# Tidying pass over the hybrid gMLP/short-conv streaming kernel: scratch-memory names, semaphore declarations and line layout

A Trainium2 kernel in raw Bass, reviewed for correctness before it was run.

## The reference

~~~python
import jax, jax.numpy as jnp
from jax import lax
import numpy as np
D_MODEL = 1024
BATCH = 1
SEQ = 512
DEPTH = 1
DEC_BATCH = 1
DEC_SEQ = 32
PAST_LEN = 256
CHUNK = 64
GMLP_CHUNK = 128
GMLP_GROUPS = 8
WIDTH_A = D_MODEL
GMLP_HEAD = WIDTH_A // GMLP_GROUPS
WIDTH_B = D_MODEL
CONV_WIDTH = 3
D_FF = ((8 * D_MODEL // 3 + 255) // 256) * 256
EPS = 1e-6
SPLITS = (WIDTH_A, WIDTH_A, WIDTH_B, WIDTH_B, WIDTH_B, D_MODEL, D_MODEL)
IN_COLS = sum(SPLITS)
SPLIT_IDX = tuple(int(i) for i in np.cumsum(SPLITS)[:-1])
kernel_name = "hybrid_gmlp_shortconv_streaming_step"
def rmsnorm(x, g):
    xf = x.astype(jnp.float32)
    r = lax.rsqrt(jnp.mean(xf * xf, axis=-1, keepdims=True) + EPS)
    return (xf * r).astype(x.dtype) * g
def layernorm(x, g, b):
    xf = x.astype(jnp.float32)
    mu = jnp.mean(xf, axis=-1, keepdims=True)
    var = jnp.mean(jnp.square(xf - mu), axis=-1, keepdims=True)
    return ((xf - mu) * lax.rsqrt(var + EPS)).astype(x.dtype) * g + b
def spatial_gate(v, w_s, b_s):
    bsz, L, _ = v.shape
    n_chunks = -(-L // GMLP_CHUNK)
    pad = n_chunks * GMLP_CHUNK - L
    vp = jnp.pad(v, ((0, 0), (0, pad), (0, 0)))
    vr = vp.reshape(bsz, n_chunks, GMLP_CHUNK, GMLP_GROUPS, GMLP_HEAD)
    mask = jnp.tril(jnp.ones((GMLP_CHUNK, GMLP_CHUNK), dtype=bool))
    ws = jnp.where(mask[None], w_s, jnp.zeros_like(w_s))
    out = jnp.einsum('gij,bcjgd->bcigd', ws, vr) + b_s.T[None, None, :, :, None]
    return out.reshape(bsz, n_chunks * GMLP_CHUNK, WIDTH_A)[:, :L]
def mixer(xn, conv_prev, w_in, ln_g, ln_b, w_s, b_s, conv_w, w_pa, w_pb, w_o):
    z = xn @ w_in
    u_a, v_a, bg, cg, hh, ga, gb = jnp.split(z, SPLIT_IDX, axis=-1)
    u = jax.nn.gelu(u_a, approximate=False)
    v = layernorm(jax.nn.gelu(v_a, approximate=False), ln_g, ln_b)
    a = u * spatial_gate(v, w_s, b_s)
    L = xn.shape[1]
    xc = jnp.concatenate([conv_prev, cg * hh], axis=1)
    conv = conv_w[0] * xc[:, :L] + conv_w[1] * xc[:, 1:L + 1] + conv_w[2] * xc[:, 2:]
    bconv = bg * conv
    m = jax.nn.sigmoid(ga) * (a @ w_pa) + jax.nn.sigmoid(gb) * (bconv @ w_pb)
    return m @ w_o, xc[:, -(CONV_WIDTH - 1):], v
def swiglu(x, w_gate, w_up, w_down):
    return (jax.nn.silu(x @ w_gate) * (x @ w_up)) @ w_down
def trunk(x, conv_states, norm_mix, w_in, ln_g, ln_b, w_s, b_s, conv_w,
          w_pa, w_pb, w_o, norm_ffn, w_gate, w_up, w_down, norm_final):
    new_conv, new_v = [], []
    for l in range(DEPTH):
        mo, c_new, v_rows = mixer(rmsnorm(x, norm_mix[l]), conv_states[l], w_in[l], ln_g[l], ln_b[l],
                                  w_s[l], b_s[l], conv_w[l], w_pa[l], w_pb[l], w_o[l])
        x = x + mo
        x = x + swiglu(rmsnorm(x, norm_ffn[l]), w_gate[l], w_up[l], w_down[l])
        new_conv.append(c_new)
        new_v.append(v_rows)
    return rmsnorm(x, norm_final), jnp.stack(new_conv), jnp.stack(new_v)
def setup_inputs(seed: int = 0) -> dict:
    key = jax.random.key(seed)
    ks = jax.random.split(key, 20)
    f32 = jnp.float32
    def nrm(k, shape, scale):
        return jax.random.normal(k, shape, f32) * scale
    return {
        "x_prompt": nrm(ks[0], (BATCH, SEQ, D_MODEL), 1.0),
        "x_sample": nrm(ks[1], (DEC_BATCH, DEC_SEQ, D_MODEL), 1.0),
        "state_conv": nrm(ks[2], (DEPTH, DEC_BATCH, CONV_WIDTH - 1, WIDTH_B), 1.0),
        "norm_mix": 1.0 + nrm(ks[3], (DEPTH, D_MODEL), 0.02),
        "w_in": nrm(ks[4], (DEPTH, D_MODEL, IN_COLS), D_MODEL ** -0.5),
        "gmlp_ln_g": 1.0 + nrm(ks[5], (DEPTH, WIDTH_A), 0.02),
        "gmlp_ln_b": nrm(ks[6], (DEPTH, WIDTH_A), 0.02),
        "w_s": nrm(ks[7], (DEPTH, GMLP_GROUPS, GMLP_CHUNK, GMLP_CHUNK), GMLP_CHUNK ** -0.5),
        "b_s": 1.0 + nrm(ks[8], (DEPTH, GMLP_GROUPS, GMLP_CHUNK), 0.02),
        "conv_w": nrm(ks[9], (DEPTH, CONV_WIDTH, WIDTH_B), CONV_WIDTH ** -0.5),
        "w_pa": nrm(ks[10], (DEPTH, WIDTH_A, D_MODEL), WIDTH_A ** -0.5),
        "w_pb": nrm(ks[11], (DEPTH, WIDTH_B, D_MODEL), WIDTH_B ** -0.5),
        "w_o": nrm(ks[12], (DEPTH, D_MODEL, D_MODEL), 0.5 * D_MODEL ** -0.5),
        "norm_ffn": 1.0 + nrm(ks[13], (DEPTH, D_MODEL), 0.02),
        "w_gate": nrm(ks[14], (DEPTH, D_MODEL, D_FF), D_MODEL ** -0.5),
        "w_up": nrm(ks[15], (DEPTH, D_MODEL, D_FF), D_MODEL ** -0.5),
        "w_down": nrm(ks[16], (DEPTH, D_FF, D_MODEL), 0.5 * D_FF ** -0.5),
        "norm_final": 1.0 + nrm(ks[17], (D_MODEL,), 0.02),
    }
def reference(x_prompt, x_sample, state_conv, norm_mix, w_in, gmlp_ln_g, gmlp_ln_b, w_s, b_s,
              conv_w, w_pa, w_pb, w_o, norm_ffn, w_gate, w_up, w_down, norm_final):
    params = (norm_mix, w_in, gmlp_ln_g, gmlp_ln_b, w_s, b_s, conv_w,
              w_pa, w_pb, w_o, norm_ffn, w_gate, w_up, w_down, norm_final)
    zero_conv = jnp.zeros((DEPTH, x_prompt.shape[0], CONV_WIDTH - 1, WIDTH_B), dtype=x_prompt.dtype)
    y_prompt, new_conv_prompt, _ = trunk(x_prompt, zero_conv, *params)
    y_sample, new_conv_sample, new_gmlp_v_sample = trunk(x_sample, state_conv, *params)
    return (y_prompt, y_sample, new_conv_prompt, new_conv_sample, new_gmlp_v_sample)
_drawn_inputs = setup_inputs
def setup_inputs(seed=0):
    import zlib
    import numpy as np
    out = dict(_drawn_inputs(seed))
    spreads = {}
    factors = {'gmlp_ln_g': 20.011,
     'gmlp_ln_b': 20.207,
     'b_s': 21.651,
     'norm_ffn': 6.997,
     'norm_final': 23.437,
     'state_conv': 3.262}
    for name, (base, spread) in spreads.items():
        noise = np.random.default_rng([zlib.crc32(name.encode()), seed]).standard_normal(out[name].shape)
        drawn = base * np.exp(spread * noise) if base else spread * noise
        out[name] = __import__('jax').numpy.asarray(drawn.astype(out[name].dtype))
    for name, factor in factors.items():
        out[name] = (out[name] * factor).astype(out[name].dtype)
    return out
~~~

## The kernel before

This version passed the check below.

Parts that the change does not touch are left out, as marked.

~~~python
from contextlib import ExitStack
import concourse.bass as bass
from concourse import mybir
F32 = mybir.dt.float32
F32R = mybir.dt.float32r
ALU = mybir.AluOpType
ACT = mybir.ActivationFunctionType
P = 128
EPS = 1e-6
PHASES = {
    "v": (1, 4, 2),
    "mix": (4, 4, 2),
    "merge_a": (4, 2, 2),
    "merge_b": (4, 2, 2),
    "out": (2, 2, 2),
    "ffn_1": (6, 2, 2),
    "down_1": (4, 2, 1),
    "ffn_2": (5, 2, 2),
    "down_2": (4, 2, 1),
}
class Phase:
    def __init__(self, name, unit0, tile0, taken):
# ... lines 23 to 26 left out
    def in_iter(self, pair, units):
        return sum(2 for s in range(units) if self.per_unit == 2 or s % 2 == pair)
    def unit(self, j, s):
        return self.unit0 + s + self.units * j
    def loads(self, j, s):
# ... lines 32 to 39 left out
def make_phases():
    unit, tile, taken, made = 0, 0, [0, 0], {}
    for name in PHASES:
        ph = made[name] = Phase(name, unit, tile, tuple(taken))
        unit += ph.iters * ph.units
        tile += ph.iters * ph.units * ph.per_unit
        for p in range(2):
            taken[p] += ph.in_iter(p, ph.units) * ph.iters
    return made
def trunk_kernel(nc, x_prompt, x_sample, state_conv, norm_mix, w_in, ln_g, ln_b, w_s, b_s, conv_w,
                 w_pa, w_pb, w_o, norm_ffn, w_gate, w_up, w_down, norm_final,
                 y_prompt, y_sample, conv_prompt, conv_sample, v_sample):
    D = w_in.shape[1]
    NP, NS = x_prompt.shape[1], x_sample.shape[1]
    N = NP + NS
    HALF = N // 2
    KD = D // P
    NF = w_gate.shape[2] // P
    NF1 = 2 * PHASES["ffn_1"][0]
    NF2 = NF - NF1
    CH = NP // P
    ROWS = [P] * CH + [NS]
    UNIT = KD * 2 * P
    XC = N + 4
    CV = XC - 2
    POOL_V = 4
    ACT_Y = (1, 3)
    H1P = NP - HALF
    ph = make_phases()
    ctx = ExitStack()
    with ctx:
        start = (nc.sbuf_base + 63) // 64 * 64
        place = [start]
        def sb(name, shape, dt=F32, at=None):
            size = 4
            for n in shape[1:]:
                size *= n
            off = place[0] if at is None else at
            t = nc.alloc_sbuf_tensor_at(name, shape, dt, offset=off)
            if at is None:
                place[0] = off + (size + 31) // 32 * 32
            return t, off
        w_raw, _ = sb("w_raw", [P, 2, UNIT])
        w_hi, _ = sb("w_hi", [P, 2, UNIT], F32R)
        w_lo, _ = sb("w_lo", [P, 2, UNIT], F32R)
        act_hi, hi_at = sb("act_hi", [P, 3 * KD, N], F32R)
        act_lo, lo_at = sb("act_lo", [P, 3 * KD, N], F32R)
        XN, A0, B0, M0, H0 = 0, KD, 2 * KD, KD, KD
        resid, resid_at = sb("resid", [P, KD, N])
        tok, tok_at = sb("tok", [P, CH + 1, D])
        wsbs, wsbs_at = sb("wsbs", [P, 2, D])
        mixbuf, mixbuf_at = sb("mixbuf", [P, XC + 4 + (CH + 1) * P + P])
        ident, _ = sb("ident", [P, P])
        ones, _ = sb("ones", [P, P])
        rows48, _ = sb("rows48", [6 * KD, P])
        cols48, _ = sb("cols48", [P, 6 * KD])
        g1_cols, _ = sb("g1_cols", [P, KD])
        r_x, _ = sb("r_x", [P, N])
        r_x2, _ = sb("r_x2", [P, N])
        states, _ = sb("states", [P, 4, KD])
        states_out, _ = sb("states_out", [4 * KD, P])
        stats, _ = sb("stats", [P, CH + 1, 2, 6])
        meanvar, _ = sb("meanvar", [P, CH + 1, 2])
        sumsq, _ = sb("sumsq", [P, CH + 1])
        msq, _ = sb("msq", [P, CH + 1])
        root, _ = sb("root", [P, CH + 1])
        rstd, _ = sb("rstd", [P, CH + 1])
        newton, _ = sb("newton", [P, CH + 1])
        assert place[0] <= nc.sbuf_usable_end
        g1_rows, _ = sb("g1_rows", [KD, P], at=hi_at + A0 * N * 4)
        lng_all, _ = sb("lng_all", [P, D], at=hi_at + A0 * N * 4 + 4 * D)
        lnb_all, _ = sb("lnb_all", [P, D], at=hi_at + A0 * N * 4 + 8 * D)
        ws_in, _ = sb("ws_in", [P, KD, P], at=hi_at + A0 * N * 4 + 12 * D)
        r_diag_x, _ = sb("r_diag_x", [P, CH + 1, P], at=lo_at + A0 * N * 4)
        junk, _ = sb("junk", [P, D], at=lo_at + A0 * N * 4 + 8 * D)
        gelu_v, _ = sb("gelu_v", [P, 2, N], at=lo_at + A0 * N * 4 + 12 * D)
        gf_all, _ = sb("gf_all", [P, D], at=hi_at + (A0 + NF1) * N * 4)
        c_sb, _ = sb("c_sb", [P, 2, N], at=resid_at)
        u_sb, _ = sb("u_sb", [P, 2, N], at=resid_at + 8 * N)
        prod, _ = sb("prod", [P, N], at=resid_at + 16 * N)
        conv, _ = sb("conv", [P, 2, CV], at=resid_at + 20 * N)
        assert 20 * N + 8 * CV <= KD * N * 4
        m_a, _ = sb("m_a", [P, KD, N], at=tok_at)
        sq_sum, _ = sb("sq_sum", [P, N], at=tok_at)
        sq_one, _ = sb("sq_one", [P, N], at=tok_at + 4 * N)
        r_all, _ = sb("r_all", [P, N], at=tok_at + 8 * N)
        gate_sb, _ = sb("gate_sb", [P, 2, N], at=tok_at + 12 * N)
        up_sb, _ = sb("up_sb", [P, N], at=tok_at + 20 * N)
        r_diag, _ = sb("r_diag", [P, CH + 1, P], at=tok_at + 24 * N)
        ws_t, _ = sb("ws_t", [P, KD, P], at=wsbs_at)
        bs_all, _ = sb("bs_all", [P, KD, P], at=wsbs_at + 4 * D)
        y_sq, _ = sb("y_sq", [P, 2, N], at=wsbs_at)
        y_sum, _ = sb("y_sum", [P, N], at=wsbs_at + 8 * N)
        assert 12 * N <= 8 * D
        xc, _ = sb("xc", [P, XC], at=mixbuf_at)
        v_stage, _ = sb("v_stage", [P, CH + 1, P], at=mixbuf_at + 4 * (XC + 4))
        ws_stage, _ = sb("ws_stage", [P, P], at=mixbuf_at + 4 * (XC + 4 + (CH + 1) * P))
        sig, _ = sb("sig", [P, 2, N], at=mixbuf_at)
        x_last, _ = sb("x_last", [P, 2, N], at=mixbuf_at)
        ps_main = ctx.enter_context(nc.psum_tensor("ps_main", [P, 2, 2, 512], F32))
        ps_t = ctx.enter_context(nc.psum_tensor("ps_t", [P, 2, 512], F32))
        ps_g = ctx.enter_context(nc.psum_tensor("ps_g", [P, 2, 512], F32))
        ps_misc = [ps_t, ps_g]
        ps_blocks = [t[:].rearrange("p b (m n) -> p (b m) n", n=P) for t in ps_misc]
        first_pair = ps_main[:, 0, :, :].rearrange("p b (m n) -> p (b m) n", n=P)
        x_blocks = [ps_blocks[0], ps_blocks[1], first_pair, ps_blocks[0], ps_blocks[1]]
        def sem(name):
            return ctx.enter_context(nc.semaphore(name))
        raw_loaded = [sem(f"raw_loaded{n}") for n in range(2)]
        first_loaded = sem("first_loaded")
        x_loaded = [sem(f"x_loaded{c}") for c in range(CH + 1)]
        g1_loaded = sem("g1_loaded")
        rows_loaded = sem("rows_loaded")
        ws_loaded = sem("ws_loaded")
        bs_loaded = sem("bs_loaded")
        ln_loaded = sem("ln_loaded")
        gf_loaded = sem("gf_loaded")
        stored = sem("stored")
        v_stored = sem("v_stored")
        hi_ready = sem("hi_ready")
        lo_ready = sem("lo_ready")
        first_hi = sem("first_hi")
        first_lo = sem("first_lo")
# ... lines 163 to 170 left out
        rows_turned = sem("rows_turned")
        cols_ready = sem("cols_ready")
        ws_turned = sem("ws_turned")
        ws_copied = sem("ws_copied")
        ws_ready = sem("ws_ready")
        squares_done = sem("squares_done")
        msq_done = sem("msq_done")
        root_done = sem("root_done")
        x_turned = sem("x_turned")
        x_diag = sem("x_diag")
        rx_spread = sem("rx_spread")
        rx_ready = sem("rx_ready")
        gelu_done = sem("gelu_done")
        u_done = sem("u_done")
        sig_done = sem("sig_done")
        x_hi = sem("x_hi")
        x_ready = sem("x_ready")
        v_turned = sem("v_turned")
        v_in_tok = sem("v_in_tok")
        stats_done = sem("stats_done")
        v_centred = sem("v_centred")
        v_step = sem("v_step")
        v_ready = sem("v_ready")
        v_ready_dve = sem("v_ready_dve")
        staged_half = sem("staged_half")
        staged = sem("staged")
        gated = sem("gated")
        gate_out = sem("gate_out")
        b_ready = sem("b_ready")
        a_ready = sem("a_ready")
        states_copied = sem("states_copied")
        states_turned = sem("states_turned")
        states_ready = sem("states_ready")
        resid_ready = sem("resid_ready")
        m_ready = sem("m_ready")
        xg_ready = sem("xg_ready")
        sq_done = sem("sq_done")
        sum_done = sem("sum_done")
        sums_turned = sem("sums_turned")
        diag_ready = sem("diag_ready")
        r_turned = sem("r_turned")
        r_ready = sem("r_ready")
        silu_done = sem("silu_done")
        h_ready = sem("h_ready")
        rstd_ready = sem("rstd_ready")
        y_turned = sem("y_turned")
        y_in_tok = sem("y_in_tok")
        ysq_done = sem("ysq_done")
        ysum_done = sem("ysum_done")
# ... lines 220 to 232 left out
        def _(sp):
            def row_blocks(w, rows, n, width):
                return w[0, rows, bass.ds(width * n, width)].rearrange("(k p) n -> p k n", p=P)
            def slot_free(p, j, s):
                sp.wait_ge(raw_loaded[s % 2], 16)
                sp.wait_ge(lo_ready, p.unit(j, s) - 2)
            def load(p, j, s, w, n):
                slot_free(p, j, s)
# ... lines 241 to 249 left out
            def load_x(c):
                sp.dma_start(tok[0:ROWS[c], c, :], x_rows(c)).then_inc(x_loaded[c], 16)
            V0, BG, CG, HH, GA, GB = (n * D // (2 * P) for n in range(1, 7))
            sp.dma_start(g1_rows[:], norm_mix[0].rearrange("(m c) -> m c", c=P)).then_inc(g1_loaded, 16)
# ... lines 254 to 270 left out
            sp.dma_start(ws_in[:], w_s[0].rearrange("g i j -> i g j")).then_inc(ws_loaded, 16)
            sp.dma_start(bs_all[:].rearrange("p g i -> p (g i)"),
                         b_s.rearrange("a g i -> a (g i)").to_broadcast((P, D))).then_inc(bs_loaded, 16)
            sp.dma_start(lng_all[:], ln_g[0:1, :].to_broadcast((P, D))).then_inc(ln_loaded, 16)
            sp.dma_start(lnb_all[:], ln_b[0:1, :].to_broadcast((P, D))).then_inc(ln_loaded, 16)
            sp.wait_ge(first_lo, 2)
            sp.dma_start(w_raw[:, 0, :].rearrange("p (k n) -> p k n", k=KD),
# ... lines 278 to 280 left out
                for s, part in enumerate((CG, HH, BG, 0)):
                    load(ph["mix"], j, s, w_in, j + part)
            sp.wait_ge(v_ready_dve, CH + 1 - POOL_V)
            sp.dma_start(v_sample[0, 0], tok[0:NS, CH, :]).then_inc(v_stored, 16)
            with sp.Fori(0, 4) as j:
                load(ph["merge_a"], j, 0, w_in, j + GA)
                load(ph["merge_a"], j, 1, w_pa, j)
            sp.wait_ge(states_ready, 1)
            sp.dma_start(conv_prompt[0, 0].rearrange("w (m c) -> (w m) c", c=P),
                         states_out[0:2 * KD, :]).then_inc(stored, 16)
            sp.dma_start(conv_sample[0, 0].rearrange("w (m c) -> (w m) c", c=P),
                         states_out[2 * KD:4 * KD, :]).then_inc(stored, 16)
            with sp.Fori(0, 4) as j:
                load(ph["merge_b"], j, 0, w_in, j + GB)
                load(ph["merge_b"], j, 1, w_pb, j)
            with sp.Fori(0, 2) as j:
                for s in range(2):
                    load(ph["out"], j, s, w_o, 2 * j + s)
            with sp.Fori(0, NF1 // 2) as j:
                load(ph["ffn_1"], j, 0, w_gate, j)
                load(ph["ffn_1"], j, 1, w_up, j)
            with sp.Fori(0, 4) as j:
                for s in range(2):
                    load_down(ph["down_1"], j, s, 0, NF1)
            sp.dma_start(gf_all[:], norm_final.rearrange("(a d) -> a d", a=1).to_broadcast((P, D))).then_inc(gf_loaded, 16)
            with sp.Fori(0, NF2 // 2) as j:
                load(ph["ffn_2"], j, 0, w_gate, j + NF1 // 2)
                load(ph["ffn_2"], j, 1, w_up, j + NF1 // 2)
            with sp.Fori(0, 4) as j:
                for s in range(2):
                    load_down(ph["down_2"], j, s, NF1 * P, NF2)
            for c in range(CH + 1):
                if c in ACT_Y:
                    sp.wait_ge(y_ready_act, ACT_Y.index(c) + 1)
                else:
                    sp.wait_ge(y_ready, c + 1 - sum(a < c for a in ACT_Y))
                dst = y_prompt[0, c * P:(c + 1) * P, :] if c < CH else y_sample[0]
                sp.dma_start(dst, tok[0:ROWS[c], c, :]).then_inc(stored, 16)
            sp.wait_ge(v_stored, 16)
            sp.wait_ge(stored, 16 * (2 + CH + 1))
        @block.tensor
        def _(pe):
            def product_half(p, j, s, i, h, blocks, x0, width, ready=None):
                pair = p.pair(s, i)
                out = ps_main[:, pair, h, 0:HALF]
                tok_h = slice(h * HALF, (h + 1) * HALF)
                for k in range(blocks):
                    if ready is not None:
                        ready(k, h)
                    at = k * width + (i * P if p.per_unit == 2 else 0)
                    whi = w_hi[:, s % 2, at:at + P]
# ... lines 332 to 337 left out
            def pair_free(p, j, s, i):
                pair = p.pair(s, i)
                if p.name != "v" or s:
                    pe.wait_ge(dve_out[pair], p.out_before(j, s, i))
            def unit(p, j, s, x0, blocks=KD, ready=None, behind={}):
                pe.wait_ge(lo_ready, p.unit(j, s))
                for i in range(p.per_unit):
                    pair_free(p, j, s, i)
                    for h in range(2):
                        product_half(p, j, s, i, h, blocks, x0, 2 * P if p.per_unit == 2 else P,
                                     ready if i == 0 and s == 0 else None)
                        if (i, h) in behind:
                            behind[i, h]()
            def turn_blocks(out, src, rows):
                for m in range(KD):
                    last = pe.transpose(out[:, m, 0:rows], src[0:rows, m * P:(m + 1) * P], ident[0:rows, 0:rows])
                return last
            def turn_tokens(out, src):
                for c in range(CH + 1):
                    dst = out[0:P, 0, c * P:(c + 1) * P] if c < CH else out[0:NS, 1, 0:P]
                    last = pe.transpose(dst, src[:, c * P:c * P + ROWS[c]], ident[:, :])
                return last
            def spread(diag, ready, chunks, done):
                pe.wait_ge(ready, chunks)
                for c in range(CH + 1):
                    n = ROWS[c]
                    dst = ps_g[:, 0, c * P:(c + 1) * P] if c < CH else ps_g[:, 1, 0:NS]
                    last = pe.matmul(dst, ones[0:n, :], diag[0:n, c, 0:n], start=True, stop=True)
                last.then_inc(done, 1)
            pe.wait_ge(consts_ready, 2)
            pe.wait_ge(g1_loaded, 16)
            pe.transpose(ps_main[:, 1, 0, 0:KD], g1_rows[:, :], ident[0:KD, 0:KD]).then_inc(g1_turned, 1)
            for c in range(CH + 1):
                pe.wait_ge(x_loaded[c], 16)
                if c >= 3:
                    pe.wait_ge(x_ready, c - 2)
                turn_blocks(x_blocks[c], tok[:, c, :], ROWS[c]).then_inc(x_turned, 1)
            pv = ph["v"]
            pe.wait_ge(x_ready, 3)
            def first_rows(k, h):
                if k % (KD // 2) == 0:
                    pe.wait_ge(first_lo, k // (KD // 2) + 1)
            product_half(pv, 0, 0, 0, 0, KD, XN, 2 * P, first_rows)
            pe.wait_ge(x_ready, CH + 1)
            product_half(pv, 0, 0, 0, 1, KD, XN, 2 * P)
            product_half(pv, 0, 0, 1, 0, KD, XN, 2 * P)
            spread(r_diag_x, x_diag, CH + 1, rx_spread)
            product_half(pv, 0, 0, 1, 1, KD, XN, 2 * P)
            def turn_v(t):
                pe.wait_ge(gelu_done, t + 1)
# ... lines 388 to 391 left out
                if t > 2:
                    pe.wait_ge(v_in_tok, t - 1)
                turn_tokens(ps_misc[t % 2], gelu_v[:, t % 2, :]).then_inc(v_turned, 1)
            for t in range(1, 2 * pv.units):
                s, i = divmod(t, 2)
                if i == 0:
                    pe.wait_ge(lo_ready, s)
                if t > 1:
                    pair_free(pv, 0, s, i)
                    for h in range(2):
                        product_half(pv, 0, s, i, h, KD, XN, 2 * P)
                turn_v(t - 1)
                if t == 1:
                    pe.wait_ge(rows_loaded, 48)
                    pe.wait_ge(rx_ready, 1)
                    pe.transpose(ps_g[:, 0, 0:6 * KD], rows48[:, :], ident[0:6 * KD, 0:6 * KD]).then_inc(rows_turned, 1)
                if t == 2:
                    pe.wait_ge(v_in_tok, 1)
                    pe.wait_ge(ws_loaded, 16)
                    for g in range(KD):
                        last = pe.transpose(ps_blocks[0][:, g, :], ws_in[:, g, :], ident[:, :])
                    last.then_inc(ws_turned, 1)
            def mix(j, behind={}):
                p = ph["mix"]
                def mix_positions(i):
                    g = 2 * j + i
                    pe.wait_ge(staged, g + 1)
                    if i == 1:
                        pe.wait_ge(gate_out, g)
                    for c in range(CH):
                        pe.matmul(ps_g[:, 0, c * P:(c + 1) * P], v_stage[:, c, :], ws_stage[:, :], start=True, stop=True)
                    pe.matmul(ps_g[:, 1, 0:NS], v_stage[0:NS, CH, :], ws_stage[0:NS, 0:NS],
                              start=True, stop=True).then_inc(gated, 1)
                unit(p, j, 0, XN, behind=behind)
                unit(p, j, 1, XN)
                unit(p, j, 2, XN)
                unit(p, j, 3, XN, behind={(0, 1): lambda: mix_positions(0), (1, 1): lambda: mix_positions(1)})
            mix(0, behind={(0, 0): lambda: turn_v(2 * pv.units - 1)})
            with pe.Fori(1, 4) as j:
                mix(j)
            pe.wait_ge(states_copied, KD)
            pe.transpose(ps_t[0:4 * KD, 0, 0:P], states[:].rearrange("p w m -> p (w m)"), ident[:, :]).then_inc(states_turned, 1)
            with pe.Fori(0, 4) as j:
                p = ph["merge_a"]
                unit(p, j, 0, XN)
                pe.wait_ge(a_ready, KD)
                unit(p, j, 1, A0)
            with pe.Fori(0, 4) as j:
                p = ph["merge_b"]
                unit(p, j, 0, XN)
                pe.wait_ge(b_ready, KD)
                unit(p, j, 1, B0)
            with pe.Fori(0, 2) as j:
                p = ph["out"]
                for s in range(2):
                    unit(p, j, s, M0, ready=lambda k, h: pe.wait_ge(m_ready, 2 * k + h + 1))
            def xg_there(k, h):
                pe.wait_ge(xg_ready, 2 * k + h + 1)
            p = ph["ffn_1"]
            def norm_sums():
                pe.wait_ge(sum_done, KD + 1)
                for c in range(CH + 1):
                    last = pe.matmul(ps_t[0:ROWS[c], 0, c:c + 1], sq_sum[:, c * P:c * P + ROWS[c]],
                                     ones[:, 0:1], start=True, stop=True)
                last.then_inc(sums_turned, 1)
            unit(p, 0, 0, XN, ready=xg_there, behind={(0, 1): norm_sums, (1, 0): lambda: spread(r_diag, diag_ready, CH + 1, r_turned)})
            unit(p, 0, 1, XN)
            with pe.Fori(1, NF1 // 2) as j:
                unit(p, j, 0, XN)
                unit(p, j, 1, XN)
            with pe.Fori(0, 4) as j:
                for s in range(2):
                    unit(ph["down_1"], j, s, H0, NF1, ready=lambda k, h: pe.wait_ge(h_ready, 2 * k + h + 1))
            with pe.Fori(0, NF2 // 2) as j:
                unit(ph["ffn_2"], j, 0, XN)
                unit(ph["ffn_2"], j, 1, XN)
            p = ph["down_2"]
            def down(j, s):
                unit(p, j, s, H0, NF2, ready=lambda k, h: pe.wait_ge(h_ready, 2 * NF1 + 2 * k + h + 1))
            def turn_y(j, s):
                pe.wait_ge(dve_out[s], p.out_before(j, s) + 2)
                turn_tokens(ps_misc[s], x_last[:, s, :]).then_inc(y_turned, 1)
            down(0, 0)
            with pe.Fori(0, 3) as j:
                down(j, 1)
                turn_y(j, 0)
                down(j + 1, 0)
                turn_y(j, 1)
            down(3, 1)
            turn_y(3, 0)
# ... lines 482 to 484 left out
            for c in range(CH + 1):
                n = ROWS[c]
                out = ps_main[0:n, 0, 0, c:c + 1]
                pe.matmul(out, y_sum[:, c * P:c * P + n], ones[:, 0:1], start=True, stop=False)
                last = pe.matmul(out, y_sq[:, 1, c * P:c * P + n], ones[:, 0:1], start=False, stop=True)
            last.then_inc(ysums_turned, 1)
        @block.scalar
        def _(act):
            def split_hi(p, j, s, norm=False):
                slot = (s + 1) % 2
                act.wait_ge(raw_loaded[slot], 16 * p.loads(j, s + 1))
                wait(act, tile_half, 2 * p.tile(j, s))
# ... lines 497 to 511 left out
            def take_x(c):
                act.wait_ge(x_turned, c + 1)
                act.copy(act_hi[:, XN:XN + KD, c * P:c * P + ROWS[c]],
                         x_blocks[c][:, :, 0:ROWS[c]]).then_inc(x_hi, 1)
            def first_unit(n, loaded):
                act.wait_ge(loaded, 16)
                hi_times_norm(0, range(n * KD // 2, (n + 1) * KD // 2)).then_inc(first_hi, 1)
            def squares(c):
                n = ROWS[c]
                act.wait_ge(x_loaded[c], 16)
                act.wait_ge(squares_done, c + 1)
                act.activation(junk[0:n, :], tok[0:n, c, :], ACT.Square,
                               accum_out=sumsq[0:n, c:c + 1]).then_inc(squares_done, 1)
            squares(0)
# ... lines 526 to 537 left out
            for t in range(2 * p.units):
# ... lines 539 to 543 left out
                if t == 1:
                    act.wait_ge(rows_turned, 1)
                    act.copy(cols48[:], ps_g[:, 0, 0:6 * KD]).then_inc(cols_ready, 1)
                if t == 2:
                    act.wait_ge(ws_turned, 1)
                    act.copy(ws_t[:], ps_blocks[0]).then_inc(ws_copied, 1)
            p = ph["mix"]
            def mix(j):
# ... lines 552 to 564 left out
            def sigmoids(p, j):
                split_hi(p, j, 0)
                for i in range(2):
                    act.wait_ge(dve_out[i], p.out_before(j, 0, i) + 2)
                    act.activation(sig[:, i, :], sig[:, i, :], ACT.Sigmoid).then_inc(sig_done, 1)
            p = ph["merge_a"]
            act.wait_ge(states_turned, 1)
            act.copy(states_out[:], ps_t[0:4 * KD, 0, 0:P]).then_inc(states_ready, 1)
            with act.Fori(0, 4) as j:
                sigmoids(p, j)
# ... lines 575 to 607 left out
            def y_squares(j, s, first=False):
                act.wait_ge(dve_out[s], p.out_before(j, s) + 2)
                if not first:
                    act.wait_ge(ysum_done, 2 * j + s)
                act.activation(y_sq[:, s, :], x_last[:, s, :], ACT.Square).then_inc(ysq_done, 1)
            act.wait_ge(silu_done, NF)
            act.wait_ge(gate_out, KD)
# ... lines 615 to 632 left out
            for c in ACT_Y:
                act.activation(tok[:, c, :], tok[:, c, :], ACT.Copy, scale=rstd[:, c:c + 1]).then_inc(y_ready_act, 1)
        @block.vector
        def _(dve):
# ... lines 637 to 655 left out
            def split_lo(p, j, s, norm=False):
                slot = (s + 1) % 2
                dve.wait_ge(hi_ready, p.unit(j, s + 1))
                if norm:
                    lo_times_norm(slot, range(KD)).then_inc(lo_ready, 1)
# ... lines 661 to 675 left out
            def done(p, j, s, i, h=1):
                dve.wait_ge(tile_half, 2 * p.tile(j, s, i) + h + 1)
            def take_x(c):
                dve.wait_ge(x_hi, c + 1)
                cols = slice(c * P, c * P + ROWS[c])
                dve.tensor_tensor(act_lo[:, XN:XN + KD, cols], x_blocks[c][:, :, 0:ROWS[c]],
                                  fbits(act_hi[:, XN:XN + KD, cols]), ALU.subtract).then_inc(x_ready, 1)
            def first_unit(n):
                dve.wait_ge(first_hi, n + 1)
# ... lines 685 to 704 left out
            dve.tensor_copy(r_x[:, 0:NP], ps_g[:, 0, :])
            dve.tensor_copy(r_x[:, NP:N], ps_g[:, 1, 0:NS]).then_inc(rx_ready, 1)
            dve.wait_ge(rx_ready, 1)
            dve.tensor_tensor(r_x2[:], r_x[:], r_x[:], ALU.mult).then_inc(rx_ready, 1)
            dve.wait_ge(rx_ready, 2)
            p = ph["v"]
            def take_v(t):
                dve.wait_ge(v_turned, t + 1)
                dve.tensor_copy(tok[:, 0:CH, t * P:(t + 1) * P],
                                ps_misc[t % 2][:, 0, :].rearrange("p (c n) -> p c n", c=CH))
                dve.tensor_copy(tok[0:NS, CH, t * P:(t + 1) * P], ps_misc[t % 2][0:NS, 1, 0:P]).then_inc(v_in_tok, 1)
            def v_stats(part):
                dve.wait_ge(v_in_tok, KD // 2 * (part + 1))
# ... lines 718 to 762 left out
            def convolve(j, i):
# ... lines 764 to 773 left out
                dve.tensor_copy(states[:, 0:2, m], xc[:, NP:NP + 2])
                dve.tensor_copy(states[:, 2:4, m], xc[:, N + 2:N + 4]).then_inc(states_copied, 1)
                y = conv[:, i, :]
                link(dve.tensor_scalar(y, xc[:, 0:CV], col(2, m), None, ALU.mult))
# ... lines 778 to 791 left out
            def gate_u(j, i):
# ... lines 793 to 799 left out
                dve.tensor_tensor(prod[:, 0:NP].rearrange("p (c n) -> p c n", c=CH),
                                  ps_g[:, 0, :].rearrange("p (c n) -> p c n", c=CH),
                                  bias.rearrange("p (a n) -> p a n", a=1).to_broadcast((P, CH, P)), ALU.add)
                dve.tensor_tensor(prod[:, NP:N], ps_g[:, 1, 0:NS], bias[:, 0:NS], ALU.add).then_inc(gate_out, 1)
                dve.wait_ge(gate_out, g + 1)
                dve.wait_ge(u_done, g + 1)
# ... lines 806 to 896 left out
            dve.wait_ge(sums_turned, 1)
            dve.tensor_scalar(msq[:, 0:CH], ps_t[:, 0, 0:CH], 1.0 / D, EPS, ALU.mult, ALU.add)
            dve.tensor_scalar(msq[0:NS, CH:CH + 1], ps_t[0:NS, 0, CH:CH + 1], 1.0 / D, EPS,
                              ALU.mult, ALU.add).then_inc(msq_done, 1)
            inverse_root(3)
            diagonals(r_diag, diag_ready)
            dve.wait_ge(r_turned, 1)
            dve.tensor_copy(r_all[:, 0:NP], ps_g[:, 0, :])
            dve.tensor_copy(r_all[:, NP:N], ps_g[:, 1, 0:NS]).then_inc(r_ready, 1)
            dve.wait_ge(r_ready, 1)
            def hidden(p, j, f0):
# ... lines 908 to 938 left out
                        split_lo(p, j, s)
                    x = halves(resid[:, 2 * j + s, :])
                    done(p, j, s, 0)
                    dve.tensor_tensor(x, x, ps_main[:, s, :, 0:HALF], ALU.add).then_inc(dve_out[s], 2)
                split_lo(p, j + 1, 0)
            p = ph["ffn_2"]
            before = steps[0]
            with dve.Fori(0, NF2 // 2) as j:
                loop(j, 0, before, per_pass)
                hidden(p, j, NF1)
            steps[0] = before + NF2 // 2 * per_pass
            p = ph["down_2"]
            def take_x2(j, s, first=False):
                if not first:
                    dve.wait_ge(ysq_done, 2 * j + s - 1)
                for h in range(2):
                    cols = slice(h * HALF, (h + 1) * HALF)
                    done(p, j, s, 0, h)
                    dve.tensor_tensor(x_last[:, s, cols], resid[:, 2 * j + s, cols], psum_half(p, s, 0, h),
                                      ALU.add).then_inc(dve_out[s], 1)
            def take_y(j, s):
                m = 2 * j + s
                dve.wait_ge(y_turned, m + 1)
                gf = gf_all[:, bass.ds(P * m, P)]
                dve.tensor_tensor(tok[:, 0:CH, bass.ds(P * m, P)], ps_misc[s][:, 0, :].rearrange("p (c n) -> p c n", c=CH),
                                  gf.rearrange("p (a n) -> p a n", a=1).to_broadcast((P, CH, P)), ALU.mult)
                dve.tensor_tensor(tok[0:NS, CH, bass.ds(P * m, P)], ps_misc[s][0:NS, 1, 0:P], gf[0:NS],
                                  ALU.mult).then_inc(y_in_tok, 1)
            dve.wait_ge(gf_loaded, 16)
            take_x2(0, 0, first=True)
            split_lo(p, 0, 1)
            take_x2(0, 1, first=True)
            take_y(0, 0)
            split_lo(p, 1, 0)
            take_x2(1, 0)
            take_y(0, 1)
            with dve.Fori(1, 3) as j:
                split_lo(p, j, 1)
                take_x2(j, 1)
                take_y(j, 0)
                split_lo(p, j + 1, 0)
                take_x2(j + 1, 0)
                take_y(j, 1)
            take_x2(3, 1)
            take_y(3, 0)
            take_y(3, 1)
            dve.wait_ge(ysums_turned, 1)
            sums = ps_main[:, 0, 0, :]
            dve.tensor_scalar(msq[:, 0:CH], sums[:, 0:CH], 1.0 / D, EPS, ALU.mult, ALU.add)
# ... lines 988 to 990 left out
            for c in range(CH + 1):
                if c not in ACT_Y:
                    n = ROWS[c]
                    dve.tensor_scalar(tok[0:n, c, :], tok[0:n, c, :], rstd[0:n, c:c + 1], None,
                                      ALU.mult).then_inc(y_ready, 1)
        @block.gpsimd
        def _(pool):
# ... lines 998 to 1000 left out
            pool.memset(rstd[:], 1.0).then_inc(stats_set, 1)
            pool.memset(ident[:], 0.0).then_inc(zero_set, 1)
            pool.memset(ones[:], 1.0).then_inc(consts_ready, 1)
            pool.wait_ge(zero_set, 1)
            pool.affine_select(out=ident[:], in_=ident[:], compare_op=ALU.not_equal, fill=1.0, base=0,
                               pattern=[[-1, P]], channel_multiplier=1).then_inc(consts_ready, 1)
            pool.memset(meanvar[:], 1.0).then_inc(pads_ready, 1)
            pool.memset(xc[:, 0:2], 0.0).then_inc(pads_ready, 1)
            pool.wait_ge(ws_copied, 1)
            pool.affine_select(out=ws_t[:], in_=ws_t[:], compare_op=ALU.is_ge, fill=0.0, base=0,
                               pattern=[[0, KD], [1, P]], channel_multiplier=-1).then_inc(ws_ready, 1)
            pool.wait_ge(ln_loaded, 32)
            for c in range(POOL_V):
                n = ROWS[c]
                pool.wait_ge(v_centred, c + 1)
                pool.tensor_tensor(tok[0:n, c, :], tok[0:n, c, :], lng_all[0:n, :], ALU.mult).then_inc(v_step, 1)
                pool.wait_ge(v_step, c + 1)
                pool.tensor_tensor(tok[0:n, c, :], tok[0:n, c, :], lnb_all[0:n, :], ALU.add).then_inc(v_ready, 1)
            def stage(g):
                pool.tensor_copy(v_stage[:, 0:CH, :], tok[:, 0:CH, bass.ds(P * g, P)])
                pool.tensor_copy(v_stage[0:NS, CH, :], tok[0:NS, CH, bass.ds(P * g, P)])
                pool.tensor_copy(ws_stage[:], ws_t[:, g, :]).then_inc(staged, 1)
            pool.wait_ge(v_ready, POOL_V)
            pool.wait_ge(v_ready_dve, CH + 1 - POOL_V)
# ... lines 1025 to 1031 left out
            pool.wait_ge(b_ready, KD)
            pool.tensor_tensor(resid[:], fbits(act_hi[:, XN:XN + KD, :]), fbits(act_lo[:, XN:XN + KD, :]),
                               ALU.add).then_inc(resid_ready, 1)
            p = ph["out"]
# ... lines 1036 to 1048 left out
            pool.wait_ge(gate_out, KD)
            pool.memset(y_sum[:], 0.0).then_inc(ysum_done, 1)
            def add_y(m, slot):
                pool.wait_ge(ysq_done, m + 1)
                pool.wait_ge(ysum_done, m + 1)
                pool.tensor_tensor(y_sum[:], y_sum[:], y_sq[:, slot, :], ALU.add).then_inc(ysum_done, 1)
            with pool.Fori(0, 3) as j:
                add_y(2 * j, 0)
                add_y(2 * j + 1, 1)
            add_y(KD - 2, 0)
INS = ["x_prompt", "x_sample", "state_conv", "norm_mix", "w_in", "gmlp_ln_g", "gmlp_ln_b", "w_s", "b_s",
       "conv_w", "w_pa", "w_pb", "w_o", "norm_ffn", "w_gate", "w_up", "w_down", "norm_final"]
def kernel(**inputs):
# ... lines 1062 to 1067 left out
    for name in INS:
        a = _np.ascontiguousarray(inputs[name])
        arrays[f"in_{name}_dram"] = a
        args.append(nc.dram_tensor(f"in_{name}_dram", a.shape, _mybir.dt.from_np(a.dtype), kind="ExternalInput").ap())
    xp, xs, st = (inputs[n].shape for n in ("x_prompt", "x_sample", "state_conv"))
    outs = [xp, xs, (st[0], xp[0]) + tuple(st[2:]), st, (st[0],) + tuple(xs)]
    for i, shape in enumerate(outs):
        args.append(nc.dram_tensor(f"out_{i}_dram", tuple(shape), _mybir.dt.float32, kind="ExternalOutput").ap())
# ... lines 1076 to 1079 left out
~~~

## The change

The revision cleans up the hand-synchronised kernel without altering its schedule. The two shared scratch regions get names that say what they hold, `spatial_mem` and `mixer_mem`. A semaphore declaration with no remaining role is dropped. Long statements on the sync, tensor and vector engines are wrapped, and the `norm_final` row view gets a local name before it is broadcast.

~~~diff
--- before.py
+++ after.py
@@ -86,10 +86,10 @@
         act_lo, lo_at = sb("act_lo", [P, 3 * KD, N], F32R)
         XN, A0, B0, M0, H0 = 0, KD, 2 * KD, KD, KD
         resid, resid_at = sb("resid", [P, KD, N])
         tok, tok_at = sb("tok", [P, CH + 1, D])
-        wsbs, wsbs_at = sb("wsbs", [P, 2, D])
-        mixbuf, mixbuf_at = sb("mixbuf", [P, XC + 4 + (CH + 1) * P + P])
+        spatial_mem, spatial_mem_at = sb("spatial_mem", [P, 2, D])
+        mixer_mem, mixer_mem_at = sb("mixer_mem", [P, XC + 4 + (CH + 1) * P + P])
         ident, _ = sb("ident", [P, P])
         ones, _ = sb("ones", [P, P])
         rows48, _ = sb("rows48", [6 * KD, P])
         cols48, _ = sb("cols48", [P, 6 * KD])
@@ -125,18 +125,18 @@
         r_all, _ = sb("r_all", [P, N], at=tok_at + 8 * N)
         gate_sb, _ = sb("gate_sb", [P, 2, N], at=tok_at + 12 * N)
         up_sb, _ = sb("up_sb", [P, N], at=tok_at + 20 * N)
         r_diag, _ = sb("r_diag", [P, CH + 1, P], at=tok_at + 24 * N)
-        ws_t, _ = sb("ws_t", [P, KD, P], at=wsbs_at)
-        bs_all, _ = sb("bs_all", [P, KD, P], at=wsbs_at + 4 * D)
-        y_sq, _ = sb("y_sq", [P, 2, N], at=wsbs_at)
-        y_sum, _ = sb("y_sum", [P, N], at=wsbs_at + 8 * N)
+        ws_t, _ = sb("ws_t", [P, KD, P], at=spatial_mem_at)
+        bs_all, _ = sb("bs_all", [P, KD, P], at=spatial_mem_at + 4 * D)
+        y_sq, _ = sb("y_sq", [P, 2, N], at=spatial_mem_at)
+        y_sum, _ = sb("y_sum", [P, N], at=spatial_mem_at + 8 * N)
         assert 12 * N <= 8 * D
-        xc, _ = sb("xc", [P, XC], at=mixbuf_at)
-        v_stage, _ = sb("v_stage", [P, CH + 1, P], at=mixbuf_at + 4 * (XC + 4))
-        ws_stage, _ = sb("ws_stage", [P, P], at=mixbuf_at + 4 * (XC + 4 + (CH + 1) * P))
-        sig, _ = sb("sig", [P, 2, N], at=mixbuf_at)
-        x_last, _ = sb("x_last", [P, 2, N], at=mixbuf_at)
+        xc, _ = sb("xc", [P, XC], at=mixer_mem_at)
+        v_stage, _ = sb("v_stage", [P, CH + 1, P], at=mixer_mem_at + 4 * (XC + 4))
+        ws_stage, _ = sb("ws_stage", [P, P], at=mixer_mem_at + 4 * (XC + 4 + (CH + 1) * P))
+        sig, _ = sb("sig", [P, 2, N], at=mixer_mem_at)
+        x_last, _ = sb("x_last", [P, 2, N], at=mixer_mem_at)
         ps_main = ctx.enter_context(nc.psum_tensor("ps_main", [P, 2, 2, 512], F32))
         ps_t = ctx.enter_context(nc.psum_tensor("ps_t", [P, 2, 512], F32))
         ps_g = ctx.enter_context(nc.psum_tensor("ps_g", [P, 2, 512], F32))
         ps_misc = [ps_t, ps_g]
@@ -191,9 +191,8 @@
         v_centred = sem("v_centred")
         v_step = sem("v_step")
         v_ready = sem("v_ready")
         v_ready_dve = sem("v_ready_dve")
-        staged_half = sem("staged_half")
         staged = sem("staged")
         gated = sem("gated")
         gate_out = sem("gate_out")
         b_ready = sem("b_ready")
@@ -301,9 +300,10 @@
                 load(ph["ffn_1"], j, 1, w_up, j)
             with sp.Fori(0, 4) as j:
                 for s in range(2):
                     load_down(ph["down_1"], j, s, 0, NF1)
-            sp.dma_start(gf_all[:], norm_final.rearrange("(a d) -> a d", a=1).to_broadcast((P, D))).then_inc(gf_loaded, 16)
+            gf_row = norm_final.rearrange("(a d) -> a d", a=1)
+            sp.dma_start(gf_all[:], gf_row.to_broadcast((P, D))).then_inc(gf_loaded, 16)
             with sp.Fori(0, NF2 // 2) as j:
                 load(ph["ffn_2"], j, 0, w_gate, j + NF1 // 2)
                 load(ph["ffn_2"], j, 1, w_up, j + NF1 // 2)
             with sp.Fori(0, 4) as j:
@@ -418,9 +418,10 @@
                     pe.wait_ge(staged, g + 1)
                     if i == 1:
                         pe.wait_ge(gate_out, g)
                     for c in range(CH):
-                        pe.matmul(ps_g[:, 0, c * P:(c + 1) * P], v_stage[:, c, :], ws_stage[:, :], start=True, stop=True)
+                        pe.matmul(ps_g[:, 0, c * P:(c + 1) * P], v_stage[:, c, :], ws_stage[:, :],
+                                  start=True, stop=True)
                     pe.matmul(ps_g[:, 1, 0:NS], v_stage[0:NS, CH, :], ws_stage[0:NS, 0:NS],
                               start=True, stop=True).then_inc(gated, 1)
                 unit(p, j, 0, XN, behind=behind)
                 unit(p, j, 1, XN)
@@ -429,9 +430,10 @@
             mix(0, behind={(0, 0): lambda: turn_v(2 * pv.units - 1)})
             with pe.Fori(1, 4) as j:
                 mix(j)
             pe.wait_ge(states_copied, KD)
-            pe.transpose(ps_t[0:4 * KD, 0, 0:P], states[:].rearrange("p w m -> p (w m)"), ident[:, :]).then_inc(states_turned, 1)
+            pe.transpose(ps_t[0:4 * KD, 0, 0:P], states[:].rearrange("p w m -> p (w m)"),
+                         ident[:, :]).then_inc(states_turned, 1)
             with pe.Fori(0, 4) as j:
                 p = ph["merge_a"]
                 unit(p, j, 0, XN)
                 pe.wait_ge(a_ready, KD)
@@ -453,9 +455,10 @@
                 for c in range(CH + 1):
                     last = pe.matmul(ps_t[0:ROWS[c], 0, c:c + 1], sq_sum[:, c * P:c * P + ROWS[c]],
                                      ones[:, 0:1], start=True, stop=True)
                 last.then_inc(sums_turned, 1)
-            unit(p, 0, 0, XN, ready=xg_there, behind={(0, 1): norm_sums, (1, 0): lambda: spread(r_diag, diag_ready, CH + 1, r_turned)})
+            unit(p, 0, 0, XN, ready=xg_there,
+                 behind={(0, 1): norm_sums, (1, 0): lambda: spread(r_diag, diag_ready, CH + 1, r_turned)})
             unit(p, 0, 1, XN)
             with pe.Fori(1, NF1 // 2) as j:
                 unit(p, j, 0, XN)
                 unit(p, j, 1, XN)
@@ -959,9 +962,10 @@
             def take_y(j, s):
                 m = 2 * j + s
                 dve.wait_ge(y_turned, m + 1)
                 gf = gf_all[:, bass.ds(P * m, P)]
-                dve.tensor_tensor(tok[:, 0:CH, bass.ds(P * m, P)], ps_misc[s][:, 0, :].rearrange("p (c n) -> p c n", c=CH),
+                dve.tensor_tensor(tok[:, 0:CH, bass.ds(P * m, P)],
+                                  ps_misc[s][:, 0, :].rearrange("p (c n) -> p c n", c=CH),
                                   gf.rearrange("p (a n) -> p a n", a=1).to_broadcast((P, CH, P)), ALU.mult)
                 dve.tensor_tensor(tok[0:NS, CH, bass.ds(P * m, P)], ps_misc[s][0:NS, 1, 0:P], gf[0:NS],
                                   ALU.mult).then_inc(y_in_tok, 1)
             dve.wait_ge(gf_loaded, 16)
~~~

## The check

The check is the build for the chip, then a run in the instruction-level simulator with its race detector on. The run must end, and the outputs must be finite and agree with the reference within bounds. The ways it can end:

A. it passes
B. a data race: two accesses to the same memory (SBUF, PSUM or DRAM) that nothing orders, a PSUM bank conflict among them
C. a semaphore race: a wait that different increments can meet, or an increment or clear that is not ordered with a wait and can change what the wait sees
D. deadlock or hang: instructions wait on each other for ever, whether the build finds the cycle, the simulator stops, or the run times out
E. NaN or inf turns up in an output or on the way
F. wrong values: finite, but they differ from the reference by more than the check allows
G. a read of memory that was never written or still holds another tile's data, or an access out of bounds
H. the build refuses the kernel: no space, an operand or instruction that the hardware rules do not allow, or a check of the builder such as low-precision accumulation
I. the chip stops the program with an error

## The review, before the run

**Scratch renames.** `wsbs` and `mixbuf` become `spatial_mem` and `mixer_mem`, with the same shapes and the same place in the `sb(...)` sequence. Every later `place[0]` is therefore unchanged.

Here N = 544, XC = 548, D = 1024 and CH = 4. The offsets work out as follows:
- `spatial_mem` holds 8192 bytes per partition. `ws_t` starts at 0 and `bs_all` at 4096. `y_sq` covers 0..4352 and `y_sum` covers 4352..6528, within `assert 12 * N <= 8 * D`.
- `mixer_mem` holds 1320 floats, or 5280 bytes. `xc` covers 0..2192, `v_stage` covers 2208..4768 and `ws_stage` covers 4768..5280, ending exactly at the edge.
- `sig` and `x_last` cover 0..4352.

All nine dependent `at=` expressions are converted: four on `spatial_mem_at` and five on `mixer_mem_at`. No old name is left in the visible text, and the new names collide with nothing visible. No alias moves, so the orderings that protect reuse still apply to the same bytes. One example is `pool.wait_ge(gate_out, KD)` before `y_sum` is cleared over `bs_all`.

**Dropped semaphore.** `staged_half` is the only removal that could change behaviour. If an omitted line still names it, building the kernel raises a NameError. If it ordered anything, a race or hang could follow.

The visible handshake does not use it:
- `stage(g)` makes all three Pool copies, two into `v_stage` and one into `ws_stage`. The last carries `.then_inc(staged, 1)`.
- The consumer waits with `pe.wait_ge(staged, g + 1)`, with g = 2j + i running 0..7 over the peeled `mix(0)` and `Fori(1, 4)`.
- The return direction uses `gated`, incremented by the last position matmul of each group, and `gate_out`.

Both staged buffers are therefore covered by `staged`, and no half-step remains for another semaphore to signal. The omitted Pool lines after `pool.wait_ge(v_ready_dve, CH + 1 - POOL_V)` deserve the least trust, because they drive `stage`. The declaration reads as a leftover. Removing it may shift the handles of later semaphores, but each is used through its Python object. The count only falls.

**`norm_final` broadcast.** `gf_row` is `norm_final.rearrange("(a d) -> a d", a=1)`, followed by the same `to_broadcast((P, D))`. The DMA keeps its place after the `down_1` loads and before the `ffn_2` loads. It still increments `gf_loaded` by 16, which matches `dve.wait_ge(gf_loaded, 16)`. `gf_row` is local to the sync function and distinct from the vector engine's `gf`.

**Wrapped tensor-engine statements.**
- The position matmuls keep `start=True, stop=True`, the same `ps_g` slices and the same `ws_stage` operand. The NS = 32 tail still carries `.then_inc(gated, 1)`.
- The state transpose still writes 32 rows of `ps_t` and increments `states_turned` once.
- The first `ffn_1` unit keeps `ready=xg_there` and both `behind` keys, `(0, 1)` and `(1, 0)`. Norm sums and the reciprocal spread are issued after the same half-products.

**Wrapped vector statement.** In `take_y`, output, input, broadcast operand and `ALU.mult` keep their order. `y_in_tok` is still incremented on the 32-row write that follows.

**Other classes.**
- Loop bounds, `dve_out` arithmetic and `lo_ready` counts are untouched, so no deadlock is introduced.
- PSUM bank assignment and accumulation flags are unchanged, so no new bank conflict arises.
- No initialisation changes: `meanvar`, `rstd` and `xc` pads are still set by Pool.
- The arithmetic, including the hi/lo splitting and norm factors, is the same, so values should match the version that passed.

The remaining doubt is a stale name in an omitted line, which would stop the build.

A 95%, B 1%, C 0.5%, D 0.5%, E 0.3%, F 0.5%, G 0.2%, H 1.7%, I 0.3%.

Forecast: A

## The result

The version passed the check.

## Which parts matter

Each of these was run through the same check:

- the change without its part at lines 195 to 305 (from `staged_half = sem("staged_half")`) of the kernel before: passed the check
- the change without its part at lines 422 to 422 (from `pe.matmul(ps_g[:, 0, c * P:(c + 1) * P], v_stage[:, c, :], ws_stage[:,`) of the kernel before: passed the check
- the change without its part at lines 433 to 433 (from `pe.transpose(ps_t[0:4 * KD, 0, 0:P], states[:].rearrange("p w m -> p (`) of the kernel before: passed the check

## Why

The change leaves every visible instruction, operand, wait and increment as it was. The passing run closes the question the review left open.

**Dropped semaphore.** In the print, `staged_half` appears only in its declaration. The hand-over of the staging buffers uses other names:
- `stage(g)` makes three Pool copies. The last carries `.then_inc(staged, 1)`.
- The tensor engine runs `pe.wait_ge(staged, g + 1)` before its position matmuls. With `g = 2 * j + i`, `mix(0)` and three trips of `Fori(1, 4)`, those waits ask for 1 to 8.

A surviving use in an executed line would raise a Python name error while the program is built. The build succeeded, so no executed line names `staged_half`, `wsbs` or `mixbuf`. The run ended, so `staged` reached at least 8. The run that kept the declaration, and also the one-line `gf_all` load, passed too, so neither form matters to this check.

**Scratch names.** Sizes and call order are the same, so `place[0]` moves as before. In bytes per partition, `ws_t` is 0..4096, `bs_all` 4096..8192, `y_sq` 0..4352 and `y_sum` 4352..6528 of the first region. In the second, `xc` is 0..2192, `v_stage` 2208..4768, `ws_stage` 4768..5280, and `sig` and `x_last` 0..4352.

The dangerous slip is a crossed base, which still builds in Python. `v_stage` placed on `spatial_mem_at` would lie at 2208..4768, over `ws_t` and the start of `bs_all`. Staging would then overwrite later groups' spatial weights and the first biases. `x_last` on that base would coincide with `y_sq`, so the squares could replace values that `turn_tokens` has yet to read. Neither was run. All nine bases are converted correctly.

**`norm_final` load.** Only the expression is split. Its place in the sync stream matters, because `gf_all` starts at block `A0 + NF1` = 20 of `act_hi`, inside the blocks from `B0` = 16 that `merge_b` multiplies.

The DMA follows the `ffn_1` loads. Unit counts of 4, 16, 8, 8 and 4 put `ffn_1` at units 40 to 51 and `merge_b` at 28 to 35. The last `ffn_1` load waits `lo_ready` for 51 - 2 = 49. `split_lo` waits on `hi_ready`, and `split_hi` on `tile_half`, so by then the `merge_b` products are finished. Part of those bodies is omitted. Moving the DMA above `merge_b` would lose that order (not run). The consumer's `dve.wait_ge(gf_loaded, 16)` still matches the one DMA.

**Wrapped calls.** The position matmuls keep `start=True, stop=True`, and the 32-row tail keeps `.then_inc(gated, 1)`. Losing that increment would starve any wait on `gated`, none of which is in the print (not run). The state transpose keeps `states_turned`, the first `ffn_1` unit keeps both `behind` keys, and `take_y` keeps its operands. Runs leaving out the wrapped matmul and the wrapped transpose also passed.

**Not settled.** No run leaves out the renames, the wrapped `ffn_1` call or the wrapped `take_y` call. They are covered by the full pass and by reading. The runs say nothing about margins in the schedule, which the version before shares.

## On a chip

No chip run is shown. The visible code issues the same operations as before, so a chip run carries the open questions the earlier version already had. One point to check there is that only the last of the three copies in `stage(g)` increments `staged`. The Trainium skill's GPSIMD Engine Reference states that an instruction completes when all eight cores are done and that a core starts the next instruction once it has finished its share of the one before; the last copy spans all 128 partitions, so this speaks for the single increment. The same page warns that consecutive Pool instructions are not a barrier between cores, which concerns a Pool read of partitions that another core wrote; these copies keep each value in its partition.

## The review in hindsight

The forecast of A was right. The deciding step was treating the removed semaphore as the only removal that could alter behaviour and then tracing the real hand-over: "The visible handshake does not use it". Checking that all nine `at=` expressions were converted, with byte ranges, closed the other likely slip. The stated residue, "a stale name in an omitted line, which would stop the build", was the right thing to leave open, and the successful build settles it.

One check was thinner than it could have been. For `gf_all` the review says that the DMA keeps its place and its increment, but not why the place matters. It matters because the destination lies inside blocks that `merge_b` reads, and counting units shows that the present place comes after those reads. That does not affect the conclusion, because the place did not move.

## What to carry to other kernels

In a tidying change to a hand-synchronised kernel, sort the edits into those that can reach the instruction stream and those that cannot, then spend the effort on the first kind. For a removed semaphore, search for every use and find the increment and wait that really order the buffer. For a renamed region that several buffers share, check each derived offset against its own base, because a crossed base raises no name error. For a wrapped call, compare the operands, flags and trailing `then_inc` one by one.
